# Expert stage: weight-chunk prefetch and the hi/lo split rescheduled across the sync, scalar, vector and tensor queues

A Trainium2 kernel in raw Bass, reviewed for correctness before it was run.

## The reference

~~~python
import math
import jax, jax.numpy as jnp
from jax import lax
import numpy as np
D_MODEL = 1024
BATCH = 1
SEQ = 1024
DEPTH = 1
HEAD_DIM = 64
FOX_HEADS = 8
FOX_WIDTH = FOX_HEADS * HEAD_DIM
MLSTM_HEADS = 8
MLSTM_QK_DIM = 32
MLSTM_V_DIM = 64
MLSTM_QK_WIDTH = MLSTM_HEADS * MLSTM_QK_DIM
MLSTM_V_WIDTH = MLSTM_HEADS * MLSTM_V_DIM
MIX_WIDTH = FOX_WIDTH + MLSTM_V_WIDTH
CONV_WIDTH = 4
FOX_BLOCK = 128
MLSTM_CHUNK = 64
SPLIT_WIDTHS = (FOX_WIDTH, FOX_WIDTH, FOX_WIDTH, FOX_HEADS,
                MLSTM_QK_WIDTH, MLSTM_QK_WIDTH, MLSTM_V_WIDTH,
                MLSTM_HEADS, MLSTM_HEADS, MLSTM_V_WIDTH)
IN_PROJ_WIDTH = sum(SPLIT_WIDTHS)
N_EXPERTS = 32
TOP_K = 4
D_EXPERT = D_MODEL
SWIGLU_ALPHA = 1.702
SWIGLU_LIMIT = 7.0
MOE_BLOCK = 128
NORM_EPS = 1e-5
kernel_name = "hymba_fox_mlstm_moe_layer"
def rms_norm(x, w):
    xf = x.astype(jnp.float32)
    y = xf * lax.rsqrt(jnp.mean(xf * xf, axis=-1, keepdims=True) + NORM_EPS)
    return (y * w.astype(jnp.float32)).astype(x.dtype)
def to_heads(t, n_heads):
    b, s, w = t.shape
    return t.reshape(b, s, n_heads, w // n_heads).transpose(0, 2, 1, 3)
def head_group_norm(t, w):
    b, h, s, d = t.shape
    tf = t.astype(jnp.float32)
    tf = tf * lax.rsqrt(jnp.mean(tf * tf, axis=-1, keepdims=True) + NORM_EPS)
    return tf.transpose(0, 2, 1, 3).reshape(b, s, h * d) * w.astype(jnp.float32)
def causal_depthwise_conv(u, w):
    c = u.shape[-1]
    return lax.conv_general_dilated(
        u, w.astype(u.dtype)[:, None, :], window_strides=(1,),
        padding=[(CONV_WIDTH - 1, 0)], dimension_numbers=('NWC', 'WIO', 'NWC'),
        feature_group_count=c)
def forgetting_attention(q, k, v, log_f):
    seq = q.shape[2]
    cum = jnp.cumsum(log_f, axis=-1)
    scale = 1.0 / math.sqrt(HEAD_DIM)
    outs = []
    for blk in range(seq // FOX_BLOCK):
        start, end = blk * FOX_BLOCK, (blk + 1) * FOX_BLOCK
        qb = q[:, :, start:end].astype(jnp.float32)
        kb = k[:, :, :end].astype(jnp.float32)
        vb = v[:, :, :end].astype(jnp.float32)
        scores = jnp.einsum('bhqd,bhkd->bhqk', qb, kb) * scale
        scores = scores + cum[:, :, start:end, None] - cum[:, :, None, :end]
        q_pos = start + jnp.arange(FOX_BLOCK)
        mask = jnp.arange(end)[None, :] <= q_pos[:, None]
        scores = jnp.where(mask, scores, -jnp.inf)
        probs = jax.nn.softmax(scores, axis=-1)
        outs.append(jnp.einsum('bhqk,bhkd->bhqd', probs, vb))
    return jnp.concatenate(outs, axis=2)
def mlstm_chunkwise(q, k, v, i_pre, log_f):
    b, h, seq, dk = q.shape
    dv = v.shape[-1]
    nc = seq // MLSTM_CHUNK
    k = k * (1.0 / math.sqrt(dk))
    def chunks(t):
        return jnp.moveaxis(t.reshape(t.shape[:2] + (nc, MLSTM_CHUNK) + t.shape[3:]), 2, 0)
    qs, ks, vs = (chunks(t.astype(jnp.float32)) for t in (q, k, v))
    is_, fs = chunks(i_pre), chunks(log_f)
    causal = jnp.tril(jnp.ones((MLSTM_CHUNK, MLSTM_CHUNK), dtype=bool))
    def step(carry, inp):
        c_s, n_s, m = carry
        qc, kc, vc, ic, fc = inp
        bcum = jnp.cumsum(fc, axis=-1)
        dmat = bcum[..., :, None] - bcum[..., None, :] + ic[..., None, :]
        dmat = jnp.where(causal, dmat, -jnp.inf)
        inter = bcum + m[..., None]
        m_t = jnp.maximum(inter, jnp.max(dmat, axis=-1))
        w_inter = jnp.exp(inter - m_t)
        s = jnp.einsum('bhtd,bhsd->bhts', qc, kc) * jnp.exp(dmat - m_t[..., None])
        num = (w_inter[..., None] * jnp.einsum('bhtd,bhde->bhte', qc, c_s)
               + jnp.einsum('bhts,bhse->bhte', s, vc))
        den = w_inter * jnp.einsum('bhtd,bhd->bht', qc, n_s) + jnp.sum(s, axis=-1)
        h_out = num / jnp.maximum(jnp.abs(den), jnp.exp(-m_t))[..., None]
        b_last = bcum[..., -1]
        g = b_last[..., None] - bcum + ic
        m_new = jnp.maximum(b_last + m, jnp.max(g, axis=-1))
        decay = jnp.exp(b_last + m - m_new)
        wk = jnp.exp(g - m_new[..., None])
        c_new = decay[..., None, None] * c_s + jnp.einsum('bhs,bhsd,bhse->bhde', wk, kc, vc)
        n_new = decay[..., None] * n_s + jnp.einsum('bhs,bhsd->bhd', wk, kc)
        return (c_new, n_new, m_new), h_out
    init = (jnp.zeros((b, h, dk, dv), jnp.float32), jnp.zeros((b, h, dk), jnp.float32),
            jnp.zeros((b, h), jnp.float32))
    _, hs = lax.scan(step, init, (qs, ks, vs, is_, fs))
    return jnp.moveaxis(hs, 0, 2).reshape(b, h, seq, dv)
def moe_ffn(h, router_w, router_b, w_gu, b_gu, w_down, b_down):
    bsz, seq, d = h.shape
    n_tok = bsz * seq
    hf = h.reshape(n_tok, d)
    logits = (hf @ router_w).astype(jnp.float32) + router_b.astype(jnp.float32)
    top_v, top_i = lax.top_k(logits, TOP_K)
    gates = jax.nn.softmax(top_v, axis=-1)
    n_slot = n_tok * TOP_K
    buf_len = -(-n_slot // MOE_BLOCK) * MOE_BLOCK + N_EXPERTS * MOE_BLOCK
    n_blocks = buf_len // MOE_BLOCK
    e_flat = top_i.reshape(-1)
    tok_flat = jnp.arange(n_slot, dtype=jnp.int32) // TOP_K
    order = jnp.argsort(e_flat)
    e_sorted, tok_sorted, w_sorted = e_flat[order], tok_flat[order], gates.reshape(-1)[order]
    counts = jnp.bincount(e_flat, length=N_EXPERTS)
    starts = jnp.cumsum(counts) - counts
    padded = ((counts + MOE_BLOCK - 1) // MOE_BLOCK) * MOE_BLOCK
    pad_end = jnp.cumsum(padded)
    pad_start = pad_end - padded
    pos = pad_start[e_sorted] + (jnp.arange(n_slot) - starts[e_sorted])
    buf_tok = jnp.zeros((buf_len,), jnp.int32).at[pos].set(tok_sorted)
    buf_w = jnp.zeros((buf_len,), jnp.float32).at[pos].set(w_sorted)
    block_e = jnp.minimum(
        jnp.searchsorted(pad_end, jnp.arange(n_blocks) * MOE_BLOCK, side='right'), N_EXPERTS - 1)
    def expert_block(args):
        idx, e = args
        xb = hf[idx]
        gu = xb @ w_gu[e] + b_gu[e]
        gate = jnp.minimum(gu[:, :D_EXPERT], SWIGLU_LIMIT)
        up = jnp.clip(gu[:, D_EXPERT:], -SWIGLU_LIMIT, SWIGLU_LIMIT)
        act = (up + 1.0) * (gate * jax.nn.sigmoid(SWIGLU_ALPHA * gate))
        return act @ w_down[e] + b_down[e]
    y = lax.map(expert_block, (buf_tok.reshape(n_blocks, MOE_BLOCK), block_e))
    y = y.reshape(buf_len, d).astype(jnp.float32) * buf_w[:, None]
    out = jnp.zeros((n_tok, d), jnp.float32).at[buf_tok].add(y)
    return out.reshape(bsz, seq, d).astype(h.dtype)
def setup_inputs(seed: int = 0) -> dict:
    key = jax.random.key(seed)
    ks = jax.random.split(key, 20)
    n = jax.random.normal
    L = DEPTH
    return {
        "x": n(ks[0], (BATCH, SEQ, D_MODEL), jnp.float32),
        "attn_norm_w": 1.0 + 0.02 * n(ks[1], (L, D_MODEL), jnp.float32),
        "w_in": n(ks[2], (L, D_MODEL, IN_PROJ_WIDTH), jnp.float32) * D_MODEL ** -0.5,
        "fox_f_bias": 3.0 + 0.5 * n(ks[3], (L, FOX_HEADS), jnp.float32),
        "fox_q_norm_w": 1.0 + 0.02 * n(ks[4], (L, HEAD_DIM), jnp.float32),
        "fox_k_norm_w": 1.0 + 0.02 * n(ks[5], (L, HEAD_DIM), jnp.float32),
        "fox_out_norm_w": 1.0 + 0.02 * n(ks[6], (L, FOX_WIDTH), jnp.float32),
        "mlstm_conv_w": 0.5 * n(ks[7], (L, CONV_WIDTH, 2 * MLSTM_QK_WIDTH), jnp.float32),
        "mlstm_i_bias": 0.1 * n(ks[8], (L, MLSTM_HEADS), jnp.float32),
        "mlstm_f_bias": 3.0 + 0.5 * n(ks[9], (L, MLSTM_HEADS), jnp.float32),
        "mlstm_out_norm_w": 1.0 + 0.02 * n(ks[10], (L, MLSTM_V_WIDTH), jnp.float32),
        "w_out": n(ks[11], (L, MIX_WIDTH, D_MODEL), jnp.float32) * MIX_WIDTH ** -0.5,
        "moe_norm_w": 1.0 + 0.02 * n(ks[12], (L, D_MODEL), jnp.float32),
        "router_w": n(ks[13], (L, D_MODEL, N_EXPERTS), jnp.float32) * D_MODEL ** -0.5,
        "router_b": 0.01 * n(ks[14], (L, N_EXPERTS), jnp.float32),
        "expert_w_gate_up": n(ks[15], (L, N_EXPERTS, D_MODEL, 2 * D_EXPERT), jnp.float32) * D_MODEL ** -0.5,
        "expert_b_gate_up": 0.01 * n(ks[16], (L, N_EXPERTS, 2 * D_EXPERT), jnp.float32),
        "expert_w_down": n(ks[17], (L, N_EXPERTS, D_EXPERT, D_MODEL), jnp.float32) * D_EXPERT ** -0.5,
        "expert_b_down": 0.01 * n(ks[18], (L, N_EXPERTS, D_MODEL), jnp.float32),
    }
def reference(x, attn_norm_w, w_in, fox_f_bias, fox_q_norm_w, fox_k_norm_w, fox_out_norm_w,
              mlstm_conv_w, mlstm_i_bias, mlstm_f_bias, mlstm_out_norm_w, w_out, moe_norm_w,
              router_w, router_b, expert_w_gate_up, expert_b_gate_up, expert_w_down,
              expert_b_down):
    split_at = [int(s) for s in np.cumsum(SPLIT_WIDTHS)[:-1]]
    for layer in range(DEPTH):
        h = rms_norm(x, attn_norm_w[layer])
        proj = h @ w_in[layer]
        (fq, fk, fv, ff, mq, mk, mv, mi, mf, mo) = jnp.split(proj, split_at, axis=-1)
        fq = rms_norm(to_heads(fq, FOX_HEADS), fox_q_norm_w[layer])
        fk = rms_norm(to_heads(fk, FOX_HEADS), fox_k_norm_w[layer])
        fv = to_heads(fv, FOX_HEADS)
        fox_log_f = jax.nn.log_sigmoid(
            (ff + fox_f_bias[layer]).astype(jnp.float32)).transpose(0, 2, 1)
        fox_y = head_group_norm(forgetting_attention(fq, fk, fv, fox_log_f),
                                fox_out_norm_w[layer])
        qk = jax.nn.silu(causal_depthwise_conv(jnp.concatenate([mq, mk], axis=-1),
                                               mlstm_conv_w[layer]))
        mq, mk = qk[..., :MLSTM_QK_WIDTH], qk[..., MLSTM_QK_WIDTH:]
        m_i = (mi + mlstm_i_bias[layer]).astype(jnp.float32).transpose(0, 2, 1)
        m_log_f = jax.nn.log_sigmoid(
            (mf + mlstm_f_bias[layer]).astype(jnp.float32)).transpose(0, 2, 1)
        m_h = mlstm_chunkwise(to_heads(mq, MLSTM_HEADS), to_heads(mk, MLSTM_HEADS),
                              to_heads(mv, MLSTM_HEADS), m_i, m_log_f)
        mlstm_y = head_group_norm(m_h, mlstm_out_norm_w[layer]) * jax.nn.sigmoid(
            mo.astype(jnp.float32))
        mixed = jnp.concatenate([fox_y, mlstm_y], axis=-1).astype(x.dtype)
        x = x + mixed @ w_out[layer]
        h2 = rms_norm(x, moe_norm_w[layer])
        x = x + moe_ffn(h2, router_w[layer], router_b[layer], expert_w_gate_up[layer],
                        expert_b_gate_up[layer], expert_w_down[layer], expert_b_down[layer])
    return x
_drawn_inputs = setup_inputs
def setup_inputs(seed=0):
    import zlib
    import numpy as np
    out = dict(_drawn_inputs(seed))
    spreads = {}
    factors = {'mlstm_i_bias': 8.0, 'expert_b_gate_up': 8.0, 'expert_b_down': 8.0}
    for name, (base, spread) in spreads.items():
        noise = np.random.default_rng([zlib.crc32(name.encode()), seed]).standard_normal(out[name].shape)
        drawn = base * np.exp(spread * noise) if base else spread * noise
        out[name] = __import__('jax').numpy.asarray(drawn.astype(out[name].dtype))
    for name, factor in factors.items():
        out[name] = (out[name] * factor).astype(out[name].dtype)
    return out
~~~

## The kernel before

This version passed the check below.

Parts that the change does not touch are left out, as marked.

~~~python
from contextlib import ExitStack
import concourse.bass as bass
from concourse import mybir
P = 128
D = 1024
S = 1024
TT = S // P
KT = D // P
H = 8
HD = 64
QK = 32
AUG = HD + 2
VA = HD + 1
NE = 32
TOPK = 4
CH = 512
W_IN = 3096
EPS = 1e-5
ALPHA = 1.702
LIMIT = 7.0
NEG = -1e30
SBMAX = S * TOPK // P + NE
SLOTS = SBMAX * P
SSB = S * TOPK // (2 * P) + NE
NCH = 6
GU = 4
HC = CH // 2
C_FQ, C_FK, C_FV, C_FF, C_MQ, C_MV, C_MI, C_MF, C_MO = 0, 512, 1024, 1536, 1544, 2056, 2568, 2576, 2584
def layer_kernel(nc, A, out):
    f32, f32r, i32, u32 = mybir.dt.float32, mybir.dt.float32r, mybir.dt.int32, mybir.dt.uint32
    ALU, ACT, AX = mybir.AluOpType, mybir.ActivationFunctionType, mybir.AxisListType
    X = AX.X
    base = (nc.sbuf_base + 63) // 64 * 64
    KB = 1024
    A_X = base
    A_W = A_X + 64 * KB
    A_RAW = A_W + 64 * KB
    A_E = A_RAW + 48 * KB
# ... lines 39 to 50 left out
    XH = rx.take("XH", [P, KT, S], f32r)
    XL = rx.take("XL", [P, KT, S], f32r)
    rw = Region(A_W, 64 * KB)
    WH = rw.take("WH", [P, 2, KT, CH], f32r)
    WL = rw.take("WL", [P, 2, KT, CH], f32r)
    RAW = Region(A_RAW, 48 * KB).take("RAW", [P, 3, KT, CH])
# ... lines 57 to 67 left out
    A_TR = ext.at
    TR = ext.take("TR", [P, TT, P])
# ... lines 70 to 78 left out
    SR = 3
# ... lines 80 to 86 left out
    GH = r1c.take("GH", [P, KT, P], f32r)
    GL = r1c.take("GL", [P, KT, P], f32r)
    R = r1c.take("R", [P, S])
# ... lines 90 to 92 left out
    bank_pairs = [nc.alloc_psum_tensor(f"banks{2 * i}_{2 * i + 1}", [P, 2 * CH], f32) for i in range(4)]
# ... lines 94 to 96 left out
    def dram(name, shape, dt=f32):
        return nc.dram_tensor(name, shape, dt, kind="Internal").ap()
# ... lines 99 to 111 left out
    def sem(name):
        held.append(nc.alloc_semaphore(name))
# ... lines 114 to 137 left out
    KINDS = ("q", "k", "v", "mv", "qk", "mo")
    COLS = (C_FQ, C_FK, C_FV, C_MV, C_MQ, C_MO)
    READER = {"q": "dve", "k": "dve", "v": "act", "mv": "act", "qk": "act", "mo": "act"}
    OUTS = [("g", 0), ("g", 1)] + [(k, j) for k in KINDS for j in range(TT)]
    RING = 6
    reads = {"dve": 0, "act": 0}
    FREED = []
# ... lines 145 to 148 left out
    STAGED = [(k, j) for k in KINDS for j in range(TT)]
    UNITS = range(len(STAGED))
    def stage1():
# ... lines 152 to 166 left out
        with nc.Block() as block:
            @block.sync
            def _(sp):
                sp.dma_start(wb1[:], A["attn_norm_w"][0].partition_broadcast(P)).then_inc(s_wb, 16)
                for t in range(TT):
# ... lines 172 to 174 left out
                    if t == 1:
# ... lines 176 to 182 left out
                        for n in (0, 1):
                            sp.dma_start(RAW[:, n], w_in[:, :, COLS[n]:COLS[n] + CH]).then_inc(s_raw[n], 16)
                for u in UNITS:
                    kind, j = STAGED[u]
                    n = u // TT
                    if j == 0 and 2 <= n + 1 < len(KINDS):
                        sp.wait_ge(s_w, n)
                        sp.dma_start(RAW[:, (n + 1) % 2], w_in[:, :, COLS[n + 1]:COLS[n + 1] + CH]).then_inc(s_raw[(n + 1) % 2], 16)
                    src = stage[:, u % SR].rearrange("p h c -> p (h c)")
                    if kind in ("q", "k"):
                        sp.wait_ge(s_scaled, u + 1)
                        sp.dma_start((dQ if kind == "q" else dK)[tok(j), :], src).then_inc(s_sent[u % SR], 16)
                    else:
                        sp.wait_ge(s_staged, u - 2 * TT + 1)
# ... lines 197 to 239 left out
            def _(act):
                link = chain(act, "s1_act")
                def split_hi(n):
                    act.wait_ge(s_raw[n % 2], 16 * (n // 2 + 1))
                    if n >= 2:
                        act.wait_ge(s_wused, n - 1)
# ... lines 246 to 286 left out
            def _(dve):
                link = chain(dve, "s1_dve")
                def split_lo(n):
                    dve.wait_ge(s_whi, n + 1)
                    dve.tensor_tensor(WL[:, n % 2], RAW[:, n % 2], WH[:, n % 2].bitcast(f32), ALU.subtract).then_inc(s_w, 1)
                dve.wait_ge(s_wb, 16)
                for t in range(TT):
# ... lines 294 to 327 left out
                for u in UNITS:
# ... lines 329 to 331 left out
                    if j == 2 and 1 <= n < len(KINDS) - 1:
                        split_lo(n + 1)
                    if kind not in ("q", "k"):
                        continue
# ... lines 336 to 339 left out
                    staged_wait(dve, u)
                    a, c = (HD, HD + 1) if kind == "q" else (HD + 1, HD)
                    dve.tensor_scalar(stage[:, u % SR, :, a:a + 1], TR[:, j, 0:H].unsqueeze(2), 1.0 if kind == "q" else -1.0, None, ALU.mult)
                    dve.memset(stage[:, u % SR, :, c:c + 1], 1.0)
                    dve.wait_ge(s_rsq, u + 1)
# ... lines 345 to 349 left out
            def _(pe):
# ... lines 351 to 361 left out
                for u in UNITS:
# ... lines 363 to 370 left out
                    if j == 0:
                        pe.wait_ge(s_w, n + 1)
                    if o >= RING:
                        e, c = FREED[o - RING]
                        pe.wait_ge(s_free[e], c)
                    b = ps[2 + o % RING]
                    for k in range(KT):
                        if kind == "qk":
                            c, cols = tok(j // 2), slice((j % 2) * CH, (j % 2 + 1) * CH)
                            last = mm3(pe, b[:], WH[:, n % 2, k, c], WL[:, n % 2, k, c], XH[:, k, cols], XL[:, k, cols], k == 0, k == KT - 1)
                        else:
                            last = mm3(pe, b[:], XH[:, k, tok(j)], XL[:, k, tok(j)], WH[:, n % 2, k], WL[:, n % 2, k], k == 0, k == KT - 1)
                    last.then_inc(s_out, 1)
# ... lines 384 to 406 left out
    U = r2.take("U", [P, 4, S + 3])
    CV = r2.take("CV", [P, 4, S])
    SG = r2.take("SG", [P, 4, S])
    QKT = r2.take("QKT", [P, 4, S])
    VAU = r2.take("VAU", [P, TT, H, VA])
    KTOK = r2.take("KTOK", [P, TT, 2 * P])
    SELA = r2.take("SELA", [P, H, P])
    SELM = r2.take("SELM", [P, H, P])
    last_row = r2.take("last_row", [P, P])
    QZ = r2.take("QZ", [P, 2, H, P])
    r2r = Region(A_RAW, 32 * KB)
    MY = r2r.take("MY", [P, TT, CH])
    MOS = r2r.take("MOS", [P, 2, CH])
    mow = r2r.take("mow", [P, CH])
    WT = r2r.take("WT", [P, H, P])
    CST = r2r.take("CST", [P, 2, 4 * VA])
    kw = r2r.take("kw", [P, 2 * P])
    r2e = Region(E0, left - (E0 - A_E))
    PT = r2e.take("PT", [P, H, P])
# ... lines 426 to 429 left out
    MB = r2e.take("MB", [P, TT + 1, H])
# ... lines 431 to 434 left out
    def stage2():
        def s2(n):
            return sem("s2_" + n)
        s_u, s_cw, s_v, s_w, s_mo = s2("u"), s2("convw"), s2("values"), s2("outw"), [s2("mo0"), s2("mo1")]
        s_qzero, s_qz, s_uz, s_sel, s_vone = s2("qzero"), s2("qz"), s2("uz"), s2("sel"), s2("vone")
        s_cv, s_sg, s_qk, s_kt, s_ktok = s2("conv"), s2("sig"), s2("qkt"), s2("kt"), s2("ktok")
# ... lines 441 to 444 left out
        with nc.Block() as block:
            @block.sync
            def _(sp):
                for j in range(4):
                    sp.dma_start(cw[:, j], A["mlstm_conv_w"][0, j].rearrange("(c p) -> p c", p=P), allow_slow_non_contiguous=True).then_inc(s_cw, 16)
                sp.dma_start(U[:, :, 3:S + 3], dQK.rearrange("(c p) s -> p c s", p=P)).then_inc(s_u, 16)
                sp.dma_start(mow[:], A["mlstm_out_norm_w"][0].partition_broadcast(P)).then_inc(s_w, 16)
                for t in range(TT):
                    sp.dma_start(VAU[:, t, :, 0:HD], dMV[tok(t), :].rearrange("p (h d) -> p h d", h=H)).then_inc(s_v, 16)
# ... lines 454 to 458 left out
            def _(pool):
# ... lines 460 to 474 left out
                pool.wait_ge(s_ex, 1)
                pool.wait_ge(s_w, 16)
                def finish(t):
                    pool.wait_ge(s_mo[t % 2], 16 * (t // 2 + 1))
# ... lines 479 to 528 left out
            def _(dve):
# ... lines 530 to 546 left out
                for c in range(4):
                    dve.wait_ge(s_sg, c + 1)
                    dve.scalar_tensor_tensor(out=QKT[:, c], in0=CV[:, c], scalar=1.0 if c < 2 else QK ** -0.5, in1=SG[:, c],
                                             op0=ALU.mult, op1=ALU.mult).then_inc(s_qk, 1)
                dve.wait_ge(s_ex, 1)
# ... lines 552 to 649 left out
    KTT = r3w.take("KTT", [P, H, S])
    VS = r3w.take("VS", [P, TT, CH])
    PB = r3w.take("PB", [P, 2, S])
    PTS = r3w.take("PTS", [P, 2, TT, P])
    QTT = Region(A_RAW + 16 * KB, 32 * KB).take("QTT", [P, H, S])
# ... lines 655 to 663 left out
    NU = TT * H
    USERS, MIXAT = [], 4
    for u_ in range(NU):
        USERS.append(("p", u_))
        if u_ >= H and u_ % H == MIXAT:
            USERS.append(("m", u_ // H - 1))
    USERS.append(("m", TT - 1))
    USER_OF = {x: i for i, x in enumerate(USERS)}
    ACT_OUT = []
    for kind_, i_ in USERS:
        ACT_OUT.append((ACT_OUT[-1] if ACT_OUT else 0) + (1 if kind_ == "p" and i_ // H >= 4 else 0))
    def stage3():
        def s3(n):
# ... lines 677 to 683 left out
        with nc.Block() as block:
            @block.sync
            def _(sp):
                for i in range(2 * TT):
                    if i >= 2:
                        sp.wait_ge(s_qkt, i - 1)
                    src = dK if i < TT else dQ
                    sp.dma_start(qks[:, i % 2], src[tok(i % TT), :]).then_inc(s_ld[i % 2], 16)
                sp.dma_start(VS[:], dV.rearrange("(t p) c -> p t c", p=P)).then_inc(s_v, 16)
# ... lines 693 to 710 left out
            def _(act):
                for i in range(2 * TT):
                    act.wait_ge(s_qkt, i + 1)
                    to = KTT if i < TT else QTT
                    act.activation(to[0:AUG, 0:4, tok(i % TT)], ps[2 * (i % 2)][0:AUG].rearrange("p (h c) -> p h c", h=4), ACT.Copy).then_inc(s_ka, 1)
                def after(u):
                    t, h = u // H, u % H
                    if t >= 4:
# ... lines 719 to 721 left out
                        act.activation(PTS[:, u % 2, 4:t + 1], ps[5][:, 0:(t - 3) * P].rearrange("p (t c) -> p t c", c=P), ACT.Copy).then_inc(s_pta, 1)
                    if u >= H and h == MIXAT:
                        mixed(t - 1)
                def mixed(t):
# ... lines 726 to 729 left out
                for u in range(NU):
                    t, h = u // H, u % H
                    act.wait_ge(s_nmax, u + 1)
                    if u >= 2:
                        act.wait_ge(s_T, USER_OF["p", u - 2] + 1)
                    if t >= 2 and h == 0:
                        act.wait_ge(s_o, t - 1)
                    if t < 4:
                        act.activation(PB[:, u % 2, 0:(t + 1) * P], ps[2 * (u % 2)][:, 0:(t + 1) * P], ACT.Exp, bias=nmax[:, u % 2:u % 2 + 1],
                                       accum_out=rowsum[:, t % 2, h:h + 1]).then_inc(s_P, 1)
                    else:
                        act.activation(PB[:, u % 2, 0:(t + 1) * P], pair(u % 2, (t + 1) * P), ACT.Exp, bias=nmax[:, u % 2:u % 2 + 1],
                                       accum_out=rowsum[:, t % 2, h:h + 1]).then_inc(s_P, 1)
                    if u >= 1:
                        after(u - 1)
                    if h == 2 and t >= 1:
                        act.wait_ge(s_o, t)
                        if t >= 2:
# ... lines 748 to 755 left out
            def _(dve):
                for i in range(2 * TT):
                    dve.wait_ge(s_qkt, i + 1)
                    to = KTT if i < TT else QTT
                    dve.tensor_copy(to[0:AUG, 4:8, tok(i % TT)], ps[2 * (i % 2) + 1][0:AUG].rearrange("p (h c) -> p h c", h=4)).then_inc(s_kd, 1)
                def after(u):
# ... lines 762 to 766 left out
                    dve.tensor_copy(PTS[:, u % 2, 0:n], ps[4][:, 0:n * P].rearrange("p (t c) -> p t c", c=P)).then_inc(s_ptd, 1)
                    if u >= H and h == MIXAT:
                        mixed(t - 1)
                def mixed(t):
# ... lines 771 to 786 left out
                for u in range(NU):
# ... lines 788 to 796 left out
                    if u >= 1:
                        after(u - 1)
                    if h == 1 and t >= 1:
                        outputs(t - 1)
                    if h == 3 and t >= 1:
                        squares(t - 1)
                after(NU - 1)
# ... lines 804 to 807 left out
            def _(pe):
# ... lines 809 to 831 left out
                def turn(u):
# ... lines 833 to 837 left out
                    last.then_inc(s_T, 1)
                    if u >= H and u % H == MIXAT:
                        mixed(t - 1)
                def mixed(t):
                    pe.wait_ge(s_mix, t + 1)
                    free_banks(USER_OF["m", t])
                    for k in range(KT):
                        src = mixf[:, t % 2, k * P:(k + 1) * P] if k < 4 else MY[:, t, (k - 4) * P:(k - 3) * P]
                        last = pe.transpose(ps[4 + k // 4][:, (k % 4) * P:(k % 4 + 1) * P], src, ident[:])
                    last.then_inc(s_T, 1)
                def values(u):
                    t, h = u // H, u % H
                    if t >= 2 and h == 0:
                        pe.wait_ge(s_o, t - 1)
                    pe.wait_ge(s_ptd, USER_OF["p", u] + 1)
# ... lines 853 to 885 left out
    def stage4():
        def s4(n):
            return sem("s4_" + n)
        s_raw, s_wb, s_rw, s_x, s_st = [s4("raw0"), s4("raw1")], s4("wb"), s4("rw"), [s4("x0"), s4("x1")], [s4("st0"), s4("st1")]
        s_sh = [s4("sh0"), s4("sh1")]
        s_hi, s_w, s_out, s_x1, s_ss, s_rs, s_h2, s_T, s_h2T, s_l, s_lg = (s4(n) for n in ("hi", "w", "out", "x1d", "ss", "rs", "h2", "T", "h2T", "l", "lg"))
        with nc.Block() as block:
            @block.sync
            def _(sp):
                for c in range(2):
                    sp.dma_start(RAW[:, c], w_out[:, :, c * CH:(c + 1) * CH]).then_inc(s_raw[c], 16)
                sp.dma_start(wb4[:], A["moe_norm_w"][0].partition_broadcast(P)).then_inc(s_wb, 16)
                sp.dma_start(rw[:], A["router_w"][0].rearrange("(k p) e -> p k e", p=P)).then_inc(s_rw, 16)
# ... lines 899 to 920 left out
            def _(act):
                for c in range(2):
                    act.wait_ge(s_raw[c], 16)
                    act.activation(WH[:, c], RAW[:, c], ACT.Copy).then_inc(s_hi, 1)
                act.wait_ge(s_w, 1)
                for t in range(TT + 1):
                    if t < TT:
# ... lines 928 to 937 left out
            def _(dve):
                for c in range(2):
                    dve.wait_ge(s_hi, c + 1)
                    dve.tensor_tensor(WL[:, c], RAW[:, c], WH[:, c].bitcast(f32), ALU.subtract).then_inc(s_w, 1)
                dve.wait_ge(s_wb, 16)
                dve.wait_ge(s_rw, 32)
# ... lines 944 to 962 left out
            def _(pe):
                pe.wait_ge(s_rw, 32)
                for t in range(TT + 1):
                    if t < TT:
                        if t >= 2:
                            pe.wait_ge(s_x1, t - 1)
                        for c in range(2):
                            pe.wait_ge(s_w, c + 1)
                            for k in range(KT):
                                last = mm3(pe, ps[2 * (t % 2) + c], XH[:, k, tok(t)], XL[:, k, tok(t)], WH[:, c, k], WL[:, c, k], k == 0, k == KT - 1)
# ... lines 973 to 1118 left out
    VH = r6.take("VH", [P, 3, KT, CH], f32r)
    VL = r6.take("VL", [P, 3, KT, CH], f32r)
    TH = r6.take("TH", [P, 2, KT, P], f32r)
    TL = r6.take("TL", [P, 2, KT, P], f32r)
    AH = r6.take("AH", [P, 2, KT, P], f32r)
    AL = r6.take("AL", [P, 2, KT, P], f32r)
# ... lines 1125 to 1134 left out
    HK = KT // 2
    KP = 1
    def stage6():
        def s6(n):
            return sem("s6_" + n)
        s_raw = [s6(f"raw{i}") for i in range(3)]
        s_hi, s_w = s6("hi"), s6("w")
        s_wp = s6("wp")
        s_mm, s_ev = s6("mm"), s6("ev")
        s_b = [s6("bias0"), s6("bias1")]
        s_bb = s6("bb")
        s_waited = s6("waited")
        s_ic, s_xg, s_xT, s_xhi, s_x = s6("ic"), [s6("xg0"), s6("xg1")], s6("xT"), s6("xhi"), s6("x")
        s_g, s_up, s_sg, s_q = s6("g"), s6("up"), s6("sg"), s6("q")
        s_a, s_aT, s_ahi, s_act = s6("a"), s6("aT"), s6("ahi"), s6("act")
        s_st, s_y0, s_warm = [s6("st0"), s6("st1")], s6("y0"), s6("warm")
        G2, N2 = 2 * GU, 2 * NCH
        def items(c, nh):
            return [(h, c * nh + h) for h in range(nh)]
# ... lines 1154 to 1165 left out
        with nc.Block() as block:
            @block.sync
            def _(sp):
                def wait(s_, value):
                    sp.wait_ge(s_, value)
                    sp.sem_inc(s_waited, 1)
                def load(c, e):
                    for g in range(2):
                        if c < GU:
                            dst = RAW[:, c % 3, :, g * HC:(g + 1) * HC]
                            src = w_gu[bass.ds(e, 1), :, :, g * D + c * HC:g * D + (c + 1) * HC]
                        else:
                            dst = RAW[:, c % 3, g * HK:(g + 1) * HK]
                            src = w_dn[bass.ds(e, 1), :, g * HK:(g + 1) * HK, (c - GU) * CH:(c - GU + 1) * CH]
                        sp.dma_start(dst, src.rearrange("a p k n -> p (a k) n")).then_inc(s_raw[c % 3], 16)
                def bias(c, e):
                    if c < GU:
                        src = b_gu[bass.ds(e, 1), :].rearrange("a (g n) -> a g n", g=2)[:, :, c * HC:(c + 1) * HC]
                        dst = brow[0:1, c % 2].rearrange("a (g n) -> a g n", g=2)
                    else:
                        src, dst = b_dn[bass.ds(e, 1), (c - GU) * CH:(c - GU + 1) * CH], brow[0:1, c % 2]
                    sp.dma_start(dst, src).then_inc(s_b[c % 2], 16)
                def body(s, nh):
                    e = sp.value_load(tab[0:1, bass.ds(s, 1), 0:1], min_val=0, max_val=NE - 1)
                    en = sp.value_load(tab[0:1, bass.ds(s + 1, 1), 0:1], min_val=0, max_val=NE - 1)
                    fb = sp.value_load(tab[0:1, bass.ds(s, 1), 1:2], min_val=0, max_val=SBMAX - nh)
                    for c in range(NCH):
                        wait(s_bb, s * NCH + (c + 2))
                        bias((c + 3) % NCH, e if c + 3 < NCH else en)
                        if c >= GU:
                            for h, i in items(c, nh):
                                wait(s_ev, s * N2 + (2 * c + (h + 1) * 2 // nh + 4))
                                rows = bass.ds(fb * P + h * P, P)
                                for q in range(2 // nh):
                                    cols = slice(q * HC, (q + 1) * HC) if nh == 1 else slice(0, CH)
                                    at = (c - GU) * CH + cols.start
                                    sp.dma_start(dY[rows, at:at + cols.stop - cols.start], gu[:, i % 2, cols]).then_inc(s_st[i % 2], 16)
                        wait(s_w, s * N2 + (2 * (c + 3) + 2))
                        wait(s_wp, s * NCH + (c + 4))
                        load(c, en)
                e0 = sp.value_load(tab[0:1, 0, 0:1], min_val=0, max_val=NE - 1)
                load(0, e0)
                bias(0, e0)
                bias(1, e0)
                load(1, e0)
                load(2, e0)
                sp.wait_ge(s_y0, 1)
                for j in range(2):
                    sp.dma_start(dY[0:P, j * CH:(j + 1) * CH], gu[:, j]).then_inc(s_st[j], 16)
                sp.wait_ge(s_bb, 1)
                bias(2, e0)
                for c in range(3):
                    sp.wait_ge(s_w, 2 * c + 2)
                    sp.wait_ge(s_wp, c + 1)
                    load(c + 3, e0)
                n = superblocks(sp, body)
                for i in range(3):
                    wait(s_raw[i], n * 64 + 64)
                for i in range(2):
                    wait(s_b[i], n * 48 + (32 - 16 * i))
                    wait(s_st[i], n * 32 + 16)
            @block.gpsimd
            def _(pool):
                def wait(s_, value):
                    pool.wait_ge(s_, value)
                    pool.sem_inc(s_waited, 1)
                def gather():
                    for h in range(2):
                        pool.indirect_dma_start(xg[:, h], None, dH2, bass.IndirectOffsetOnAxis(ap=icur[:, h:h + 1], axis=0)).then_inc(s_xg[h], 16)
                def spread(c):
                    pool.partition_broadcast(bb[:, c % 2], brow[0:1, c % 2], P).then_inc(s_bb, 1)
                def split_lo(i):
                    ks = slice(KT - KP, KT)
                    pool.tensor_tensor(VL[:, i, ks], RAW[:, i, ks], VH[:, i, ks].bitcast(f32), ALU.subtract).then_inc(s_wp, 1)
                def body(s, nh):
                    fb = pool.value_load(tab[0:1, bass.ds(s + 1, 1), 1:2], min_val=0, max_val=SBMAX - 1)
                    for c in range(NCH):
                        n = c + 1
                        wait(s_ev, s * N2 + (2 * c + 4))
                        wait(s_b[n % 2], s * 48 + 16 * (n // 2 + 1))
                        spread(n)
                        if c < GU:
                            for h, i in items(c, nh):
                                w = 2 // nh
                                wait(s_ev, s * N2 + (2 * c + (h + 1) * w + 4))
                                pool.tensor_scalar(gu[:, i % 2, HC:CH], gu[:, i % 2, HC:CH], LIMIT, -LIMIT, ALU.min, ALU.max).then_inc(s_up, w)
                        wait(s_hi, s * N2 + (2 * (c + 3) + 2))
                        split_lo(c % 3)
                        if c == 0:
                            wait(s_xT, s * 2 + 2)
                            wait(s_xg[1], s * 16 + 16)
                            pool.tensor_copy(icur[:], idxall[:, bass.ds(fb, 2)]).then_inc(s_ic, 1)
                            wait(s_ic, s + 2)
                            gather()
                pool.tensor_copy(icur[:], idxall[:, 0:2]).then_inc(s_ic, 1)
# ... lines 1261 to 1264 left out
                for c in range(3):
                    pool.wait_ge(s_hi, 2 * c + 2)
                    split_lo(c)
                n = superblocks(pool, body)
                wait(s_xg[0], n * 16 + 16)
                wait(s_xg[1], n * 16 + 16)
            @block.scalar
            def _(act):
                def split_hi(i, hf):
                    ks = slice(hf * HK, (hf + 1) * HK)
                    act.activation(VH[:, i, ks], RAW[:, i, ks], ACT.Copy).then_inc(s_hi, 1)
                def tokens_hi(h):
                    act.activation(TH[:, h].rearrange("p k c -> p (k c)"), pair(3, D), ACT.Copy).then_inc(s_xhi, 1)
                def act_hi(s, i, nh):
                    c, h, w = i // nh, i % nh, 2 // nh
                    act.wait_ge(s_aT, s * G2 + (i + 1) * w)
                    act.activation(AH[:, h, 2 * c:2 * c + 2].rearrange("p k c -> p (k c)"), ps[4 + i % 2][:, 0:HC], ACT.Copy).then_inc(s_ahi, w)
                def body(s, nh):
                    w = 2 // nh
                    act.wait_ge(s_warm, s + 1)
                    act.activation(warm[:], onec[:], ACT.Sigmoid).then_inc(s_warm, 1)
                    if nh == 2:
                        act.wait_ge(s_xT, s * 2 + 2)
                        tokens_hi(1)
                    else:
                        act.wait_ge(s_xT, s * 2 + 2)
                        act.sem_inc(s_xhi, 1)
                    for c in range(NCH):
                        for h, i in items(c, nh):
                            if c == GU and h == 0:
                                act_hi(s, i - 1, nh)
                                act.wait_ge(s_xT, s * 2 + 3)
                                tokens_hi(0)
                            if h == nh - 1:
                                act.wait_ge(s_mm, s * N2 + (2 * c + 2))
                                act.wait_ge(s_raw[c % 3], s * 64 + 32 * ((c + 3) // 3 + 1))
                                split_hi(c % 3, 0)
                            if 1 <= i < GU * nh:
                                act_hi(s, i - 1, nh)
                            if c < GU:
                                act.wait_ge(s_g, s * G2 + (i + 1) * w)
                                act.activation(sg[:, i % 2], gu[:, i % 2, 0:HC], ACT.Sigmoid, scale=ALPHA).then_inc(s_sg, w)
                            if h == nh - 1:
                                split_hi(c % 3, 1)
                for c in range(3):
                    act.wait_ge(s_raw[c], 32)
                    split_hi(c, 0)
                    split_hi(c, 1)
                    if c == 0:
                        act.wait_ge(s_xT, 1)
                        tokens_hi(0)
                act.activation(warm[:], onec[:], ACT.Copy).then_inc(s_warm, 1)
                superblocks(act, body)
            @block.vector
            def _(dve):
                def split_lo(i, hf, rounded):
                    dve.wait_ge(s_hi, rounded)
                    ks = slice(hf * HK, (hf + 1) * HK - (KP if hf else 0))
                    dve.tensor_tensor(VL[:, i, ks], RAW[:, i, ks], VH[:, i, ks].bitcast(f32), ALU.subtract).then_inc(s_w, 1)
                def tokens_lo(h, count):
                    dve.wait_ge(s_xhi, count)
                    dve.tensor_tensor(TL[:, h].rearrange("p k c -> p (k c)"), pair(3, D), TH[:, h].rearrange("p k c -> p (k c)").bitcast(f32), ALU.subtract).then_inc(s_x, 1)
                def act_lo(s, i, nh):
                    c, h, w = i // nh, i % nh, 2 // nh
                    dve.wait_ge(s_ahi, s * G2 + (i + 1) * w)
                    dve.tensor_tensor(AL[:, h, 2 * c:2 * c + 2].rearrange("p k c -> p (k c)"), ps[4 + i % 2][:, 0:HC],
                                      AH[:, h, 2 * c:2 * c + 2].rearrange("p k c -> p (k c)").bitcast(f32), ALU.subtract).then_inc(s_act, w)
                def body(s, nh):
                    w = 2 // nh
                    if nh == 2:
                        tokens_lo(1, s * 2 + 2)
                    else:
                        dve.wait_ge(s_xhi, s * 2 + 2)
                        dve.sem_inc(s_x, 1)
                    for c in range(NCH):
                        for h, i in items(c, nh):
                            b = i % 2
                            if c == GU and h == 0:
                                act_lo(s, i - 1, nh)
                                tokens_lo(0, s * 2 + 3)
                            dve.wait_ge(s_a, s * G2 + (2 + min(G2, max(0, i - 1) * w)))
                            if i < 2:
                                dve.wait_ge(s_st[b], s * 32 + 16)
                            elif i - 2 >= GU * nh:
                                dve.wait_ge(s_st[b], s * 32 + 32)
                            dve.wait_ge(s_mm, s * N2 + (i + 1) * w)
                            dve.wait_ge(s_bb, s * NCH + (c + 1))
                            dve.tensor_tensor(gu[:, b], ps[2 * (c % 2) + h], bb[:, c % 2], ALU.add).then_inc(s_ev, w)
                            if c < GU:
                                dve.wait_ge(s_ev, s * N2 + ((i + 1) * w + 4))
                                dve.tensor_scalar(gu[:, b, 0:HC], gu[:, b, 0:HC], LIMIT, None, ALU.min).then_inc(s_g, w)
                            if h == nh - 1:
                                split_lo(c % 3, 0, s * N2 + (2 * (c + 3) + 1))
                            if 1 <= i < GU * nh:
                                act_lo(s, i - 1, nh)
                            if c < GU:
                                dve.wait_ge(s_sg, s * G2 + (i + 1) * w)
                                dve.tensor_tensor(sg[:, b], gu[:, b, 0:HC], sg[:, b], ALU.mult).then_inc(s_q, w)
                                dve.wait_ge(s_q, s * G2 + (i + 1) * w)
                                dve.wait_ge(s_up, s * G2 + (i + 1) * w)
                                dve.scalar_tensor_tensor(out=qa[:, b], in0=gu[:, b, HC:CH], scalar=1.0, in1=sg[:, b], op0=ALU.add, op1=ALU.mult).then_inc(s_a, w)
                            if h == nh - 1:
                                split_lo(c % 3, 1, s * N2 + (2 * (c + 3) + 2))
                dve.memset(gu[:], 0.0).then_inc(s_y0, 1)
                dve.sem_inc(s_a, 2)
                dve.sem_inc(s_ev, 4)
                dve.sem_inc(s_act, 2)
                for c in range(3):
                    split_lo(c, 0, 2 * c + 1)
                    split_lo(c, 1, 2 * c + 2)
                    if c == 0:
                        tokens_lo(0, 1)
                superblocks(dve, body)
            @block.tensor
            def _(pe):
                def tokens(h, arrived, taken=None):
                    pe.wait_ge(s_xg[h], arrived)
                    if taken is not None:
                        pe.wait_ge(s_x, taken)
                    for k in range(KT):
                        last = pe.transpose(ps[6 + k // 4][:, (k % 4) * P:(k % 4 + 1) * P], xg[:, h, k * P:(k + 1) * P], ident[:])
                    last.then_inc(s_xT, 1)
                def product(s, o, c, lh, ll, ks):
                    for k in ks:
                        if k % HK == 0:
                            pe.wait_ge(s_w, s * N2 + (2 * c + 1 + k // HK))
                        if k == KT - KP:
                            pe.wait_ge(s_wp, s * NCH + (c + 1))
                        last = mm3(pe, o, lh[:, k], ll[:, k], VH[:, c % 3, k], VL[:, c % 3, k], k == 0, k == KT - 1)
                    return last
                def turned(s, i, nh):
                    w = 2 // nh
                    pe.wait_ge(s_a, s * G2 + (2 + (i + 1) * w))
                    pe.wait_ge(s_act, s * G2 + (2 + max(0, i - 1) * w))
                    for j in range(2):
                        last = pe.transpose(ps[4 + i % 2][:, j * P:(j + 1) * P], qa[:, i % 2, j * P:(j + 1) * P], ident[:])
                    last.then_inc(s_aT, w)
                def body(s, nh):
                    w = 2 // nh
                    if nh == 2:
                        tokens(1, s * 16 + 16, s * 2 + 1)
                    else:
                        pe.wait_ge(s_x, s * 2 + 1)
                        pe.sem_inc(s_xT, 1)
                    for c in range(NCH):
                        if c == GU:
                            tokens(0, s * 16 + 32, s * 2 + 2)
                        pe.wait_ge(s_ev, s * N2 + (2 * c + 2))
                        for h, i in items(c, nh):
                            o = ps[2 * (c % 2) + h]
                            if i == 1 and c == 0:
                                pe.wait_ge(s_x, s * 2 + 2)
                            if c < GU:
                                product(s, o, c, TH[:, h], TL[:, h], range(KT)).then_inc(s_mm, w)
                                if i >= 1:
                                    turned(s, i - 1, nh)
                            elif i == GU * nh:
                                pe.wait_ge(s_act, s * G2 + (2 + ((GU - 2) * nh + 1) * w))
                                product(s, o, c, AH[:, h], AL[:, h], range(KT - 2))
                                turned(s, i - 1, nh)
                                pe.wait_ge(s_act, s * G2 + (2 + ((GU - 1) * nh + 1) * w))
                                product(s, o, c, AH[:, h], AL[:, h], range(KT - 2, KT)).then_inc(s_mm, w)
                            else:
                                pe.wait_ge(s_act, s * G2 + (2 + G2))
                                product(s, o, c, AH[:, h], AL[:, h], range(KT)).then_inc(s_mm, w)
                tokens(0, 16)
                superblocks(pe, body)
    r7 = Region(A_X, 128 * KB)
    yk = r7.take("yk", [P, 2, TOPK, D])
    acc = r7.take("acc", [P, 2, D])
    def stage7():
        def s7(n):
            return sem("s7_" + n)
        s_x, s_k, s_a, s_o = [s7("x0"), s7("x1")], [s7("y0"), s7("y1")], s7("acc"), [s7("out0"), s7("out1")]
        with nc.Block() as block:
            @block.sync
            def _(sp):
                for t in range(TT + 1):
                    if t < TT:
                        if t >= 2:
                            sp.wait_ge(s_o[t % 2], 16 * (t // 2))
# ... lines 1446 to 1469 left out
_INS = ["x", "attn_norm_w", "w_in", "fox_f_bias", "fox_q_norm_w", "fox_k_norm_w", "fox_out_norm_w", "mlstm_conv_w",
        "mlstm_i_bias", "mlstm_f_bias", "mlstm_out_norm_w", "w_out", "moe_norm_w", "router_w", "router_b",
        "expert_w_gate_up", "expert_b_gate_up", "expert_w_down", "expert_b_down"]
def kernel(**inputs):
# ... lines 1474 to 1479 left out
    for name in _INS:
        a = _np.ascontiguousarray(inputs[name])
        arrays[f"in_{name}"] = a
        args[name] = nc.dram_tensor(f"in_{name}", a.shape, _mybir.dt.from_np(a.dtype), kind="ExternalInput").ap()
    out = nc.dram_tensor("out_0", (1, S, D), _mybir.dt.float32, kind="ExternalOutput").ap()
# ... lines 1485 to 1488 left out
~~~

## The change

The change refills each raw weight slot one chunk step later and takes weight splitting off the path from one chunk's product to the next. The vector engine finishes the second half of chunk c+2 early in step c, and the sync queue then loads chunk c+5 into the freed slot. The last activation transpose of the gate/up phase is split into hi and lo parts inside step GU-1. The first down product is cut in three, so that transpose can be issued after only four k-tiles.

~~~diff
--- before.py
+++ after.py
@@ -1199,11 +1199,11 @@
                                 for q in range(2 // nh):
                                     cols = slice(q * HC, (q + 1) * HC) if nh == 1 else slice(0, CH)
                                     at = (c - GU) * CH + cols.start
                                     sp.dma_start(dY[rows, at:at + cols.stop - cols.start], gu[:, i % 2, cols]).then_inc(s_st[i % 2], 16)
-                        wait(s_w, s * N2 + (2 * (c + 3) + 2))
-                        wait(s_wp, s * NCH + (c + 4))
-                        load(c, en)
+                        wait(s_w, s * N2 + (2 * (c + 2) + 2))
+                        wait(s_wp, s * NCH + (c + 3))
+                        load((c + 5) % NCH, e if c == 0 else en)
                 e0 = sp.value_load(tab[0:1, 0, 0:1], min_val=0, max_val=NE - 1)
                 load(0, e0)
                 bias(0, e0)
                 bias(1, e0)
@@ -1213,15 +1213,15 @@
                 for j in range(2):
                     sp.dma_start(dY[0:P, j * CH:(j + 1) * CH], gu[:, j]).then_inc(s_st[j], 16)
                 sp.wait_ge(s_bb, 1)
                 bias(2, e0)
-                for c in range(3):
+                for c in range(2):
                     sp.wait_ge(s_w, 2 * c + 2)
                     sp.wait_ge(s_wp, c + 1)
                     load(c + 3, e0)
                 n = superblocks(sp, body)
                 for i in range(3):
-                    wait(s_raw[i], n * 64 + 64)
+                    wait(s_raw[i], n * 64 + (64 if i < 2 else 32))
                 for i in range(2):
                     wait(s_b[i], n * 48 + (32 - 16 * i))
                     wait(s_st[i], n * 32 + 16)
             @block.gpsimd
@@ -1291,21 +1291,21 @@
                         act.sem_inc(s_xhi, 1)
                     for c in range(NCH):
                         for h, i in items(c, nh):
                             if c == GU and h == 0:
-                                act_hi(s, i - 1, nh)
                                 act.wait_ge(s_xT, s * 2 + 3)
                                 tokens_hi(0)
-                            if h == nh - 1:
-                                act.wait_ge(s_mm, s * N2 + (2 * c + 2))
-                                act.wait_ge(s_raw[c % 3], s * 64 + 32 * ((c + 3) // 3 + 1))
-                                split_hi(c % 3, 0)
                             if 1 <= i < GU * nh:
                                 act_hi(s, i - 1, nh)
                             if c < GU:
                                 act.wait_ge(s_g, s * G2 + (i + 1) * w)
                                 act.activation(sg[:, i % 2], gu[:, i % 2, 0:HC], ACT.Sigmoid, scale=ALPHA).then_inc(s_sg, w)
                             if h == nh - 1:
+                                act.wait_ge(s_mm, s * N2 + (2 * c + 2))
+                                act.wait_ge(s_raw[c % 3], s * 64 + 32 * ((c + 3) // 3 + 1))
+                                split_hi(c % 3, 0)
+                                if c == GU - 1:
+                                    act_hi(s, i, nh)
                                 split_hi(c % 3, 1)
                 for c in range(3):
                     act.wait_ge(s_raw[c], 32)
                     split_hi(c, 0)
@@ -1339,9 +1339,8 @@
                     for c in range(NCH):
                         for h, i in items(c, nh):
                             b = i % 2
                             if c == GU and h == 0:
-                                act_lo(s, i - 1, nh)
                                 tokens_lo(0, s * 2 + 3)
                             dve.wait_ge(s_a, s * G2 + (2 + min(G2, max(0, i - 1) * w)))
                             if i < 2:
                                 dve.wait_ge(s_st[b], s * 32 + 16)
@@ -1352,27 +1351,32 @@
                             dve.tensor_tensor(gu[:, b], ps[2 * (c % 2) + h], bb[:, c % 2], ALU.add).then_inc(s_ev, w)
                             if c < GU:
                                 dve.wait_ge(s_ev, s * N2 + ((i + 1) * w + 4))
                                 dve.tensor_scalar(gu[:, b, 0:HC], gu[:, b, 0:HC], LIMIT, None, ALU.min).then_inc(s_g, w)
-                            if h == nh - 1:
-                                split_lo(c % 3, 0, s * N2 + (2 * (c + 3) + 1))
                             if 1 <= i < GU * nh:
                                 act_lo(s, i - 1, nh)
+                            if h == 0 and c != GU - 1:
+                                split_lo((c + 2) % 3, 1, s * N2 + (2 * (c + 2) + 2))
                             if c < GU:
                                 dve.wait_ge(s_sg, s * G2 + (i + 1) * w)
                                 dve.tensor_tensor(sg[:, b], gu[:, b, 0:HC], sg[:, b], ALU.mult).then_inc(s_q, w)
                                 dve.wait_ge(s_q, s * G2 + (i + 1) * w)
                                 dve.wait_ge(s_up, s * G2 + (i + 1) * w)
                                 dve.scalar_tensor_tensor(out=qa[:, b], in0=gu[:, b, HC:CH], scalar=1.0, in1=sg[:, b], op0=ALU.add, op1=ALU.mult).then_inc(s_a, w)
+                            if h == 0 and c == GU - 1:
+                                split_lo((c + 2) % 3, 1, s * N2 + (2 * (c + 2) + 2))
                             if h == nh - 1:
-                                split_lo(c % 3, 1, s * N2 + (2 * (c + 3) + 2))
+                                if c == GU - 1:
+                                    act_lo(s, i, nh)
+                                split_lo(c % 3, 0, s * N2 + (2 * (c + 3) + 1))
                 dve.memset(gu[:], 0.0).then_inc(s_y0, 1)
                 dve.sem_inc(s_a, 2)
                 dve.sem_inc(s_ev, 4)
                 dve.sem_inc(s_act, 2)
                 for c in range(3):
                     split_lo(c, 0, 2 * c + 1)
-                    split_lo(c, 1, 2 * c + 2)
+                    if c < 2:
+                        split_lo(c, 1, 2 * c + 2)
                     if c == 0:
                         tokens_lo(0, 1)
                 superblocks(dve, body)
             @block.tensor
@@ -1418,11 +1422,13 @@
                                 product(s, o, c, TH[:, h], TL[:, h], range(KT)).then_inc(s_mm, w)
                                 if i >= 1:
                                     turned(s, i - 1, nh)
                             elif i == GU * nh:
+                                pe.wait_ge(s_act, s * G2 + (2 + ((GU - 3) * nh + 1) * w))
+                                product(s, o, c, AH[:, h], AL[:, h], range(HK))
+                                turned(s, i - 1, nh)
                                 pe.wait_ge(s_act, s * G2 + (2 + ((GU - 2) * nh + 1) * w))
-                                product(s, o, c, AH[:, h], AL[:, h], range(KT - 2))
-                                turned(s, i - 1, nh)
+                                product(s, o, c, AH[:, h], AL[:, h], range(HK, KT - 2))
                                 pe.wait_ge(s_act, s * G2 + (2 + ((GU - 1) * nh + 1) * w))
                                 product(s, o, c, AH[:, h], AL[:, h], range(KT - 2, KT)).then_inc(s_mm, w)
                             else:
                                 pe.wait_ge(s_act, s * G2 + (2 + G2))
~~~

## The check

The check is the build for the chip, then a run in the instruction-level simulator with its race detector on. The run must end, and the outputs must be finite and agree with the reference within bounds. The ways it can end:

A. it passes
B. a data race: two accesses to the same memory (SBUF, PSUM or DRAM) that nothing orders, a PSUM bank conflict among them
C. a semaphore race: a wait that different increments can meet, or an increment or clear that is not ordered with a wait and can change what the wait sees
D. deadlock or hang: instructions wait on each other for ever, whether the build finds the cycle, the simulator stops, or the run times out
E. NaN or inf turns up in an output or on the way
F. wrong values: finite, but they differ from the reference by more than the check allows
G. a read of memory that was never written or still holds another tile's data, or an access out of bounds
H. the build refuses the kernel: no space, an operand or instruction that the hardware rules do not allow, or a check of the builder such as low-precision accumulation
I. the chip stops the program with an error

## The review, before the run

Chunks are numbered within superblock s. Chunk c uses slot c%3, and 6%3 = 0, so slots stay aligned across superblocks.

**s_w (vector).** The prologue now gives 5: chunks 0 and 1 whole, chunk 2 first half. Step c adds chunk c+2 half 1, reaching 12s+2c+6, then chunk c+3 half 0, reaching 12s+2c+7. Six steps add 12. The order stays half 0, half 1, chunk by chunk, so PE's `2 * c + 1 + k // HK` still names the right half. At c=3 the late `split_lo((c + 2) % 3, 1, ...)` still precedes `split_lo(c % 3, 0, ...)`, also for nh=1, where both run in one trip.

**RAW reuse.** Step c waits s_w 12s+2c+6 and s_wp 6s+c+3. Pool has 3 from the prologue plus one per step, so both mean chunk c+2 is fully split. Scalar's reads are covered because vector waited on s_hi first. The load goes to slot (c+5)%3 = (c+2)%3. Only chunk 5 (c=0) belongs to `e`; the rest belong to `en`. The prologue loads chunks 3 and 4 only, with waits 2 and 4.

**s_raw.** Slots 0 and 1 hold 64 after the prologue and slot 2 holds 32; each gains 64 per superblock. Scalar's wait at c=2 is 64s+64, met by chunk 5 from step 0. At c=5 it is 64s+96, met by chunk 8 from step 3. The final waits of 64, 64 and 32 above 64n match.

**VH/VL reuse.** Scalar rewrites slot c%3 after s_mm 12s+2c+2. The deferred vector write to slot (c+2)%3 = (c-1)%3 follows that s_hi, hence the products of chunk c-1. PE is then on chunk c or c+1, in other slots. Pool's k=7 and vector's k=4..6 do not overlap.

**Deadlock, the main risk.** Scalar's `act_hi(s, i, nh)` at c=GU-1 needs PE's last `turned`, issued in chunk 4.
- PE reaches it after tokens(0), whose gather is in pool step 0. It also needs s_ev 12s+10 (chunk 2), chunk 4 half 0 (vector step 1), and s_act 2+(nh+1)w.
- `turned` needs the last s_a, which vector posts before its own `act_lo(s, i, nh)`. That s_a needs the sigmoid, now before scalar's split, and the pool clamp, before pool's s_hi wait.
- Scalar first waits for chunk 3's s_mm and RAW chunk 6. Sync loads chunk 6 in step 1, after vector step 1 and pool step 0.
- Nothing here waits on vector's `act_lo(last)`, so no cycle exists. The nh=1 and nh=2 orders both close.

Vector's deferred split in step c waits only for scalar's step c-1. Sync in steps 4 and 5 waits for that step's eviction before loading chunks 9 and 10, which are first needed two steps later.

**s_act thresholds.** k=0..3 needs items (c=0,h=0) and (c=1,h=0), so count nh+1. k=4,5 needs 2nh+1 and k=6,7 needs 3nh+1. The three waits say exactly this. Each transpose is still split once: items 0..GU*nh-2 in the usual place, the last in step GU-1.

**PSUM.** The interleaved transposes use banks 4 and 5, the product uses banks 0 and 1, tokens use 6 and 7. The start flag fires only at k=0 and stop only at k=7, so the pause in accumulation is safe; the PSUM page of the Trainium skill ties bit clearing to the written bank. `turned` waits for act_lo two items back before reusing a bank.

**Other buffers.** TH[:,0] is rewritten after s_xT 2s+3, which follows chunk 3's products. AH writes touch k-tiles PE is not reading. sg is protected by s_g, which follows s_a two items back. gu, brow and dY keep their direct s_ev, s_bb and s_st waits, so the earlier s_w wait removes no ordering they need.

**Uninitialised reads.** VL half 1 of chunk 2 is first written in step 0, and PE waits for s_w 6 before reading it.

**Numerics.** The k order and operands are unchanged.

**Least trusted.** The three-engine chain around `act_hi`/`act_lo` at c=GU-1, together with the hidden `superblocks` helper.

A 91%, B 2%, C 2%, D 3%, E 0.3%, F 0.7%, G 0.4%, H 0.4%, I 0.2%.

Forecast: A.

## The result

The version passed the check.

## Which parts matter

Each of these was run through the same check:

- the change without its part at lines 1203 to 1205 (from `wait(s_w, s * N2 + (2 * (c + 3) + 2))`) of the kernel before: deadlocked ("DeadlockException: Deadlock detected! / simulate(): machine quiescent with 9 timeline(s) still parked — deadlock: /   core 0 I-7200: parked on SemWait { wait: SyncWait { sync_type: semaphore, id: 104, ant_name: Some("s6_w"), wait_mode: sem_ge_reg, wait_value: None, wait_reg: Some("SP_tmp_7197") }, receive_overhead_ns: 0 }")
- the change without its part at lines 1217 to 1223 (from `for c in range(3):`) of the kernel before: failed with a data race ("RaceCondition: Single-core race (core 0) / WRITE(RAW_53) without proper synchronization with prior op WRITE(RAW_53) that updates s6_raw2 to 48, but this WRITE only waited on s6_raw2 >= 32 since its last clear or decrement (164 increments before that are not counted). Both are SDMA packets (numbered per (queue, engine) ring, over the whole run, in the order their producers registered them): prior is packets on HWDGE queue of SP (qSPDynamicHW) engines 0,1,2,3,4,5,6,7,8,9,10,11,12,13,14,15 (#193 on engine 0); current is packets on HWDGE queue of SP (qSPDyna")
- the change without its part at lines 1295 to 1308 (from `act_hi(s, i - 1, nh)`) of the kernel before: passed the check

## Why

Two counts carry the schedule: which chunk each load brings, and how far `s_w` has come. Chunks are numbered inside one superblock `s`, and chunk c uses slot c % 3.

**Loads.** The prologue loads chunks 0 to 4. Step 0 of the body loads chunk 5 through `load((c + 5) % NCH, e if c == 0 else en)`, and steps 1 to 5 load chunks 6 to 10, which are chunks 0 to 4 of the next superblock's expert. Every chunk is loaded once. Slots 0 and 1 hold 64 after the prologue and slot 2 holds 32. Each slot gains 64 per superblock, as `n * 64 + (64 if i < 2 else 32)` asks.

Two runs show that prologue and body must move together.
- **Old body, new prologue.** No load of chunk 5 is left.
  - Sync at c = 2 waits for `s_w` 12 before its load into slot 2.
  - Vector can post 10 in step 2. Post 11 is the first half of chunk 5, which waits for scalar's split.
  - Scalar at c = 2 waits for `s_raw[2]` at 64, which stands at 32.
  - Only sync's load, behind its own wait, can raise it. The run deadlocked with sync's wait on `s6_w` among those parked.
- **Old prologue, new body.** Chunk 5 is loaded twice.
  - The prologue's last load waits for `s_w` 6, which vector posts in step 0.
  - The body's step 0 asks for 6 again, finds it met, and writes slot 2 once more.
  - The detector names a prior write to RAW that brings `s6_raw2` to 48. That is the first half-load of chunk 5, 32 + 16. The later write had waited only for 32.

**Reuse of RAW.** Step c waits for `s_w` 12s + 2c + 6 and `s_wp` 6s + c + 3. Vector posts 5 in the prologue and two per step, always half 0 before half 1 of a chunk, so the first count means that vector has read both halves of chunk c + 2. Pool reads the last k-tile, and `s_wp` covers that read. Scalar's reads are covered because vector waited for `s_hi`. Keeping chunk 2's second half in the vector prologue beside the new body would put `s_w` one ahead, and PE could read half a VL slot too early (not run).

**Last transpose of the gate/up phase.** In step GU-1, vector posts the last `s_a` before it reaches `act_lo(s, i, nh)`. PE needs that `s_a` for its `turned`, scalar's `act_hi` needs the transpose, and `act_lo` needs `act_hi`. The chain runs one way. With `act_lo` ahead of the instruction that posts `s_a`, vector would wait for a result of its own later work (not run).

Scalar's half of this move is not needed to pass this check: the run without it passed. There the last `act_hi` runs at c = GU before `tokens_hi(0)`, and vector's `act_lo` waits until then.

**First down product.** The three waits on `s_act` ask for nh + 1, 2nh + 1 and 3nh + 1 items. The last item of each count completes k-tiles 0–3, 4–5 and 6–7 of h = 0 in turn. The accumulation already paused for `turned` before the change; the transposes use banks 4 and 5, the product bank 0.

**Not settled.** The vector part and the PE part were not removed one at a time, so no run shows whether either is needed. The `superblocks` helper is left out, so the runs do not show how often each of nh = 1 and nh = 2 was executed.

## On a chip

Nothing shown ran on a chip. The VectorE page of the Trainium skill warns that a high rate of semaphore increments from one engine can deadlock another on trn2, and asks that dense completion increments from several engines be spaced. This stage's code posts increments from four compute engines at nearly every step; the simulator pass does not settle whether that matters here.

## The review in hindsight

The forecast was right. The part that the runs bear out most directly is the counting of loads, `s_w` and `s_raw` together: "Only chunk 5 (c=0) belongs to `e`; the rest belong to `en`. The prologue loads chunks 3 and 4 only, with waits 2 and 4." The two failing runs break exactly this agreement, once with chunk 5 never loaded and once with it loaded twice. The 64, 64 and 32 worked out for the final waits fit the same picture.

The place named as least trusted was the three-engine chain around `act_hi` and `act_lo` at c = GU-1. The argument that it has no cycle holds. The run without the scalar part shows that the chain also closes with scalar's old order, so that half of the chain was less fragile than its place in the review suggests. The hand-over from sync's prologue to its body's step 0 was a brittle spot: undoing either side alone failed. No run shows a step of the review to be wrong. Its line that PE is on chunk c or c+1 during the deferred write is too narrow: with nh = 1 at c = 4 the printed waits also allow PE on the first half of chunk c + 2, in the same slot. That is harmless, because PE then reads k-tiles 0–3 and the deferred write goes to k-tiles 4–6.

## What to carry to other kernels

When a prefetch moves by one step, list which chunk each prologue and body load brings, and check that every chunk is loaded exactly once. Here undoing sync's body alone left a chunk unloaded and deadlocked, and undoing sync's prologue alone loaded a chunk twice and raced. Recount the final waits per slot in the same pass. A reorder inside one engine's queue may be only a matter of timing: the scalar part here could be left out and the check still passed.
